# A change to a kernel

A Trainium2 kernel in Tile. Each change is traced through the code before it is run; then its result is given, and at the end why.

## The inputs

From the reference program:

~~~python
D_MODEL = 1024
BATCH = 1
SEQ = 1024
DEPTH = 2
DEC_BATCH = 8
DEC_SEQ = 4
PAST_LEN = 2048
PAGE_SIZE = 128
N_AB = (DEPTH + 1) // 2
N_ML = DEPTH // 2
A_HEADS = 8
HEAD_DIM = 64
A_WIDTH = A_HEADS * HEAD_DIM
A_BRANCHES = ((128, 1), (512, 4), (2048, 16))
A_WIN = 2048
A_STEPS = A_BRANCHES[0][0] // A_BRANCHES[0][1]
A_BLK = 128
ATTN_SCALE = HEAD_DIM ** -0.5
POOL_SIZES = (2, 4, 8, 16)
N_POOL = len(POOL_SIZES)
B_WIDTH = D_MODEL // 2
B_GROUP = B_WIDTH // N_POOL
POOL_BUF = max(POOL_SIZES) - 1
AB_IN = 3 * A_WIDTH + B_WIDTH
AB_MIX = A_WIDTH + B_WIDTH
ML_INNER = 2 * D_MODEL
ML_HEADS = 4
ML_HD = ML_INNER // ML_HEADS
ML_CONV = 4
ML_QKV_BLOCK = 4
ML_CHUNK = 64
D_FF = 4 * D_MODEL
RMS_EPS = 1e-6
LN_EPS = 1e-5
kernel_name = 'hybrid_dilated_pool_mlstm_step'
~~~

The reference program's inputs, by name, type and shape:

~~~text
x_prompt: float32 [1, 1024, 1024]
x_sample: float32 [8, 4, 1024]
cache_a_k: float32 [1, 8, 2048, 8, 64]
cache_a_v: float32 [1, 8, 2048, 8, 64]
state_pool: float32 [1, 8, 15, 512]
state_ml_C: float32 [1, 8, 4, 512, 512]
state_ml_n: float32 [1, 8, 4, 512]
state_ml_m: float32 [1, 8, 4]
state_ml_conv: float32 [1, 8, 3, 2048]
norm_mix: float32 [2, 1024]
norm_ffn: float32 [2, 1024]
norm_final: float32 [1024]
ab_w_in: float32 [1, 1024, 2048]
ab_w_pool: float32 [1, 4, 128, 128]
ab_pool_scale: float32 [1, 512]
ab_w_out: float32 [1, 1024, 1024]
ml_w_in: float32 [1, 1024, 4096]
ml_w_conv: float32 [1, 4, 2048]
ml_b_conv: float32 [1, 2048]
ml_w_q: float32 [1, 512, 4, 4]
ml_w_k: float32 [1, 512, 4, 4]
ml_w_v: float32 [1, 512, 4, 4]
ml_w_i: float32 [1, 6144, 4]
ml_b_i: float32 [1, 4]
ml_w_f: float32 [1, 6144, 4]
ml_b_f: float32 [1, 4]
ml_norm: float32 [1, 2048]
ml_skip: float32 [1, 2048]
ml_w_out: float32 [1, 2048, 1024]
ffn_w1: float32 [2, 1024, 4096]
ffn_w2: float32 [2, 4096, 1024]
~~~

## The kernel

This version passes the check below. Parts that the changes do not touch are left out, as marked.

~~~python
from contextlib import nullcontext
import numpy as np
import concourse.bass as bass
import concourse.tile as tile
from concourse import mybir
F32 = mybir.dt.float32
F32R = mybir.dt.float32r
AF = mybir.ActivationFunctionType
OP = mybir.AluOpType
PSUM = bass.MemoryType.PSUM
P = 128
D = 1024
KD = D // P
NPR = 1024
SB, ST = 8, 4
NSA = SB * ST
NT = NPR + NSA
CW = 384
# ... lines 19 to 23 left out
H, HD = 8, 64
NQT = NPR // P
# ... lines 26 to 31 left out
LC = 256
def chunks(total, width):
    return [(c, min(width, total - c)) for c in range(0, total, width)]
def weave(*steps, beat=lambda: None):
    order = sorted(((k + 0.5) / n, i) for i, (_, n) in enumerate(steps) for k in range(n))
    for _, i in order:
        next(steps[i][0], None)
        beat()
def late(n, gen):
    for _ in range(n):
        yield
    yield from gen
def steps(gen, n):
    for _ in range(n):
        next(gen, None)
def seqs(ap):
    return ap.rearrange("p (b t) -> p b t", b=SB)
class Net:
    def __init__(self, tc, a):
# ... lines 51 to 54 left out
        self.wpool = self.pool("wpool", bufs=2)
# ... lines 56 to 61 left out
        self.R = self.consts.tile([P, NT], F32, name="rstd")
# ... lines 63 to 67 left out
    def pool(self, name, bufs=1, side="left", **kw):
        cm = self.tc.tile_pool(name=name, bufs=bufs, side=side, **kw)
        p = cm.__enter__()
        self.cms.append((p, cm))
        return p
    def close(self, *pools):
        for q in pools:
            at = next(i for i, (p, _) in enumerate(self.cms) if p is q)
            self.cms.pop(at)[1].__exit__(None, None, None)
# ... lines 77 to 85 left out
    def pair(self, pool, shape, tag, bufs=1):
# ... lines 87 to 92 left out
    def wraw(self, src):
        raw = self.wpool.tile([P, 8, P], F32, name="wraw", tag="wraw", bufs=2)
        self.nc.sync.dma_start(raw, src)
        return raw
    def wparts(self, raw, n, eng, w=None):
        w = w or self.pair(self.wpool, [P, 8, P], "w", bufs=2)
        for k in chunks(8, 8 // n):
            k = slice(k[0], sum(k))
            self.split(w[0][:, k], w[1][:, k], raw[:, k], eng=eng)
        return w
    def mm3(self, ps, w, x, first=True, last=True, more=False):
        mm = self.nc.tensor.matmul
        mm(ps, w[0], x[0], start=first, stop=False, skip_group_check=more)
        mm(ps, w[0], x[1], start=False, stop=False, skip_group_check=more)
        mm(ps, w[1], x[0], start=False, stop=last, skip_group_check=more)
    def psum(self, bufs):
        self.pmm, self.tag, self.bufs = self.pool("pmm", space=PSUM), "mm", bufs
    def bank(self, width):
        return self.pmm.tile([P, 512], F32, name="mm", tag=self.tag, bufs=self.bufs)[:, :width]
    def product(self, w, x, c0, cw):
        ps = self.bank(cw)
        for _ in self.product_steps(ps, w, x, c0, cw, len(w)):
# ... lines 115 to 140 left out
    def tiles(pair, lo=0, hi=KD):
# ... lines 142 to 149 left out
    def square(self, src, m, c0, w, then=None):
# ... lines 151 to 155 left out
        else:
# ... lines 157 to 159 left out
            if m < KD - 2 or c0 + w < NT:
# ... lines 161 to 163 left out
        if m == KD - 1:
            steps = self.finish_norm(c0, w, self.parts.pop(c0))
            n = 1 if c0 + w == NT else 2
            self.after(n, lambda: (next(steps), self.after(n, lambda: then(c0, w, next(steps)) if then else next(steps))))
    def finish_norm(self, c0, n, parts, bank=None):
        nc = self.nc
        tiles = [min(t, n - P) for t, _ in chunks(n, P)]
        k = len(tiles)
        r = self.consts.tile([P, 4], F32, name="rcol", tag="rcol", bufs=2)[:, :k]
        bank = bank or (lambda: self.bank(512))
        pc = bank()
# ... lines 175 to 181 left out
        pr = bank()[:, :n]
        for i, t0 in enumerate(tiles):
            new = slice(i * P - t0, P)
# ... lines 185 to 191 left out
    def operands(self, hs, ops, k):
        tt = self.nc.vector.tensor_tensor
        def parts(i, rows):
            for c in range(2):
                self.split(ops[:, i, c, k, 0], ops[:, i, c, k, 1], hs[:, rows, c * CS:(c + 1) * CS])
                yield
        yield from parts(slice(0, 3), slice(1, 4))
# ... lines 199 to 203 left out
        yield from parts(slice(3, 7), slice(0, 4))
    def left_operands(self, raw, s):
# ... lines 206 to 208 left out
        def slot(srcs):
            self.wn ^= 1
            n = srcs.shape[1]
            w = self.wpool.tile([P, 2, 4, P], F32R, name="w", tag=f"w{self.wn}", bufs=2)
# ... lines 213 to 226 left out
    def down(self, x, de, ops, sums, take):
# ... lines 228 to 235 left out
        for mp in range(4):
            acc, out = {}, {}
            order = iter(self.ORDER)
            for n in range(4 * mp, 4 * mp + 4):
                prepare(n + 3)
                for w in ready.pop(0):
                    i = next(order)
                    for c in range(2):
                        if i == 0:
                            acc[c] = self.bank(CS)
# ... lines 246 to 255 left out
    def ffn(self, layer, x, xg, fed, plain=0, beside=None):
        nc, a = self.nc, self.a
        fp = self.pool("ffn", side="right")
        hs = [fp.tile([P, 4, HT], F32, name="hs0"), self.hs]
        rows = [[t[:, 2 * i:2 * i + 2].rearrange("p b t -> p (b t)") for i in range(2)] for t in hs]
        row0, row1 = (t.rearrange("p b t -> p (b t)") for t in hs)
        self.yo = [row0[:, i * 2 * CW:(i + 1) * 2 * CW].rearrange("p (k t) -> p k t", k=2) for i in range(2)]
        sums = [row1[:, i * 8 * P:(i + 1) * 8 * P].rearrange("p (s k c) -> p s k c", s=4, k=2) for i in range(2)]
# ... lines 264 to 276 left out
        def up(j, steps=iter(()), each=None):
            for i in range(2):
                w = self.wparts(take(), 1, nc.gpsimd)
                for c0, cw in CH:
                    ps = self.product(self.tiles(w), self.tiles(xg), c0, cw)
                    r = rows[j][i][:, c0:c0 + cw]
                    nc.vector.scalar_tensor_tensor(r, ps, 0.0, self.R[:, c0:c0 + cw], op0=OP.max, op1=OP.mult)
                    nc.scalar.activation(r, r, AF.Square)
                    next(steps, None)
# ... lines 286 to 289 left out
        def first():
            for i in range(2):
                for c0, cw in CH:
                    parts(i, rows[0][i][:, c0:c0 + cw], c0, cw)
# ... lines 294 to 298 left out
        if plain:
            pp = self.pool("plain", side="right")
            self.beside = beside = beside(pp)
            for f in range(plain):
                h = [self.pair(pp, [P, NT], "h", bufs=4) for _ in range(4)]
# ... lines 304 to 307 left out
            for _ in beside:
                pass
            self.close(pp)
        sp = self.pool("strassen", side="right")
# ... lines 312 to 315 left out
        h = [[flat[:, (2 * i + l) * NT:(2 * i + l + 1) * NT] for l in range(2)] for i in range(4)]
        wt = [[flat[:, 8 * NT + (2 * i + l) * 8 * P:][:, :8 * P].rearrange("p (k c) -> p k c", c=P) for l in range(2)] for i in range(2)]
        de = self.pool("de", space=PSUM)
# ... lines 319 to 323 left out
        up(1, first(), 2)
# ... lines 325 to 327 left out
        self.close(de, sp, fp)
    def project_into(self, x, unit, xs, fed=None, first=None, pool=None):
        cut = isinstance(xs, dict)
        for mps in ((0, 1, 2, 3),) if pool else ((0,), (1,), (2, 3)) if fed or cut else ((0,), (1,), (2,), (3,)):
            w = {mp: self.tiles(first.pop(0) if first else self.wunit(unit(mp), (pool[mp] if isinstance(pool, list) else pool) if mp < 2 else None))
# ... lines 333 to 341 left out
    def project(self, m, evac):
        w = self.tiles(self.wunit(self.a["ab_w_in"][m]))
        for c0, cw in CH:
            ps = self.bank(cw)
            yield from self.product_steps(ps, w, self.tiles(self.xg), c0, cw, 2)
            evac(c0, cw, ps)
    def outs(self, p):
        nc, a, ap = self.nc, self.a, self.ap
        own = self.own[p % 2]
        q, k = ([own.tile([P, NPR], F32R, name=f"{n}{hh}", tag=f"{n}{hh}") for hh in range(2)] for n in "qk")
        if p < 2:
            kl = own.tile([P, 2, NPR], F32R, name="kl", tag="w2" if p else "kl")
# ... lines 354 to 361 left out
        def halves(o, r, c0, cw):
            e = min(c0 + cw, NPR)
            for hh in range(2):
                own, other = (slice(i * HD, i * HD + HD) for i in (hh, 1 - hh))
                nc.scalar.activation(o[hh][own, c0:e], r[own, :e - c0], AF.Copy)
                yield r[own, :e - c0], o[hh][own, c0:e].bitcast(F32), o[hh][other, c0:e], own, e
        def q_out(c0, cw, ps):
            r = raw(cw)
            nc.vector.scalar_tensor_tensor(r, ps, HD ** -0.5, self.R[:, c0:c0 + cw], op0=OP.mult, op1=OP.mult)
            for src, hi, rest, _, _ in halves(q, r, c0, cw):
                nc.vector.tensor_tensor(rest, src, hi, op=OP.subtract)
            if c0 + cw == NT:
                s = r[:, cw - NSA:].rearrange("p (b t) -> p b t", t=ST)
                for hh in range(2):
                    rows = slice(hh * HD, hh * HD + HD)
                    o = self.qb[rows, p].rearrange("p b (t h) -> p b t h", h=H)
                    nc.gpsimd.tensor_copy(o[:, :, :, 2 * p + hh], s[rows])
        def k_out(c0, cw, ps):
# ... lines 380 to 382 left out
            for hh, (src, hi, rest, own, e) in enumerate(halves(k, r, c0, cw)):
                nc.gpsimd.tensor_copy(rest, hi)
                nc.vector.tensor_tensor(kl[hh][own, c0:e], src, hi, op=OP.subtract)
            if c0 + cw == NT:
                nc.gpsimd.tensor_copy(self.ks[:, p], r[:, cw - NSA:])
        def v_out(c0, cw, ps):
# ... lines 389 to 391 left out
            n = min(c0 + cw, NPR) - c0
# ... lines 393 to 398 left out
            g = slice(c0 // P, (c0 + n) // P)
# ... lines 400 to 404 left out
    def softmax(self, pool, pr, scores, mask):
        nc = self.nc
        st = pool.tile([P, 6], F32, name="st", tag="st", bufs=4)
        for i, (s, c0, c1) in enumerate(scores):
# ... lines 409 to 412 left out
        nc.scalar.activation(pr, pr, AF.Exp, bias=st[:, 3:4], accum_out=st[:, 4:5])
        nc.vector.reciprocal(st[:, 5:6], st[:, 4:5])
        nc.vector.tensor_scalar(pr, pr, st[:, 5:6], None, op0=OP.mult)
    def attend(self):
        nc, ap = self.nc, self.ap
        def scores(p, hh, i):
            q, k, kl, _ = self.qkv[p]
            n = (i + 1) * P
            ss = []
            for c0, cw in chunks(n, 512):
# ... lines 423 to 427 left out
            self.softmax(ap, pr, ss, self.mask[:, NPR - n:])
# ... lines 429 to 480 left out
        c0, cw = CH[c]
        sums = self.prs[c % 2][:, :2 * cw].rearrange("p (m t) -> p m t", m=2)
# ... lines 483 to 501 left out
    def begin(self):
        nc = self.nc
        def unit(m, w=None):
            raw = self.wpool.tile([P, 8, P], F32, name="wraw", tag="wraw", bufs=2)
# ... lines 506 to 515 left out
        for c, (c0, cw) in enumerate(CH):
            done = []
            for i, w in enumerate(ws):
                ps = self.bank(cw) if i < 2 else self.pat.tile([P, 512], F32, name="s", tag="s", bufs=3)[:, :cw]
                steps(self.product_steps(ps, w, self.tiles(self.xg), c0, cw, 8), 1)
# ... lines 521 to 526 left out
            for ps, (_, f) in zip(done, outs):
                f(c0, cw, ps)
    def attention(self):
        self.ap = self.pool("attn", side="right")
        self.pat = self.pool("pat", space=PSUM)
        self.own = [self.pool("pair", side="right"), self.ap]
        self.mask = self.ap.tile([P, NPR], F32, name="mask")
# ... lines 534 to 538 left out
        self.close(self.own[0])
        kp = self.pool("cache", side="right")
        self.uin = self.pool("uin")
        pmm = self.pmm
        scores = self.sample_scores(kp, lambda: [pmm.tile([P, 512], F32, name="mm", tag="mm", bufs=2)[:, :w] for w in (512, NSLOT - 512)])
        self.pmm, self.tag, self.bufs = self.pat, "s", 3
# ... lines 545 to 547 left out
        steps(scores, 1)
        self.close(kp, self.pat, self.ap, pmm)
# ... lines 550 to 567 left out
    def sample_values(self, sp):
# ... lines 569 to 571 left out
        for g in range(2):
# ... lines 573 to 584 left out
            for kt in range(8):
# ... lines 586 to 588 left out
                for b4 in range(4):
                    rows = slice(32 * b4, 32 * b4 + 32)
                    nc.tensor.matmul(po[rows], prt[:P if kt < 7 else NSA, kt, rows], vc[:, b4] if kt < 7 else self.vs,
# ... lines 592 to 599 left out
            for hh in range(2):
                rows = slice(hh * HD, (hh + 1) * HD)
                nc.vector.tensor_copy(ao[rows], pa[rows, :, hh])
            c0 = NPR + g * 16
            nc.sync.dma_start(self.att[:, :, c0:c0 + 16].rearrange("a p t -> p a t"), ao)
    def pool_input(self, g):
        nc, W = self.nc, PB + NPR
# ... lines 607 to 610 left out
        def enter(c0, cw, ps):
            e = min(c0 + cw, NPR) - c0
            nc.vector.tensor_tensor(U[:, PB + c0:PB + c0 + e], ps[:, :e], self.R[:, c0:c0 + e], op=OP.mult)
            if e < cw:
                nc.vector.tensor_tensor(us[:, :, PB:], seqs(ps[:, e:]), seqs(self.R[:, NPR:]), op=OP.mult)
# ... lines 616 to 621 left out
    def pool_mixer(self, up, b):
# ... lines 623 to 631 left out
        W = PB + NPR
        def group(g):
# ... lines 634 to 636 left out
            def out(c0, cw, ps):
                if enter:
                    enter(c0, cw, ps)
                e = min(c0 + cw, NPR) - c0
# ... lines 641 to 643 left out
                for _ in range(g + 1):
# ... lines 645 to 648 left out
                if c0 == 0:
                    i = lead
                    first = cur[:, lead:2 * lead]
                    nc.vector.tensor_tensor(first, first, corr[:, :lead], op=OP.mult)
                    nc.vector.tensor_tensor(first, first, U[:, PB:PB + lead], op=OP.subtract)
                ph = [t[:, :cw] for t in self.pair(up, [P, CW], "ph", bufs=3)]
# ... lines 655 to 660 left out
                self.split(ph[0][:, :e], ph[1][:, :e], cur[:, lead:lead + e])
                if e < cw:
                    self.split(seqs(ph[0][:, e:]), seqs(ph[1][:, e:]), cs)
                self.after(4, lambda f=mapped: f(c0, cw, ph))
            def mapped(c0, cw, ph, g=g):
                ps = self.bank(cw)
                self.mm3(ps, [t[:, g] for t in wp], ph)
# ... lines 668 to 671 left out
        for g, other in ((2, 3), (1, None), (0, None)):
            other = group(other) if other else iter(())
            for i, _ in enumerate(group(g)):
# ... lines 675 to 680 left out
    def open_stream(self):
        self.sp = self.pool("sums")
        self.hs = self.sp.tile([P, 4, HT], F32, name="hs")
        sums = self.hs.rearrange("p b t -> p (b t)")
        self.ss, self.sq = sums[:, :NT], [sums[:, NT + i * CW:NT + (i + 1) * CW] for i in range(2)]
        self.xp = self.pool("xp")
        self.x = self.xp.tile([P, KD, NT], F32, name="x")
# ... lines 688 to 690 left out
    def even_layer(self):
        nc, a, tc = self.nc, self.a, self.tc
        dram = self.dram = self.pool("dram", space=bass.MemoryType.DRAM)
        self.att = dram.tile([4, P, NT], F32, name="att")
        keep = self.pool("keep", side="right")
# ... lines 696 to 701 left out
        self.xgp = self.pool("xg0")
        self.xg = self.pair(self.xgp, [P, KD, NT], "xg")
        self.attention()
        self.psum(4)
        hl = self.pool("hl", side="right")
        b = [self.pair(hl, [P, NT], "hl", bufs=4) for _ in range(4)]
        self.pss = self.pool("pss", space=PSUM)
        sv = self.pool("values", side="right")
        up = self.pool("means")
        weave((self.pool_mixer(up, b), 40), (late(2, self.sample_values(sv)), 19))
        self.close(up, self.uin, sv, self.pss)
# ... lines 713 to 715 left out
        self.project_into(self.x, lambda mp: a["ab_w_out"][1, mp], b[::-1], first=w)
        ain = self.pool("ain", side="right")
        ar = [ain.tile([P, NT], F32, name="ar", tag="ar", bufs=4) for _ in range(4)]
        al = [self.pair(hl, [P, NT], "hl", bufs=4) for _ in range(4)]
        for p in range(4):
            nc.sync.dma_start(ar[p], self.att[p])
        for c0, cw in CH:
# ... lines 723 to 726 left out
        self.close(ain, hl, keep, self.pmm)
        self.psum(4)
    def gate_weights(self, gp, wif, gw, m):
# ... lines 730 to 732 left out
        ps = self.bank(16)
# ... lines 734 to 737 left out
    def up_project(self, keep):
        nc, a = self.nc, self.a
        ph = self.pool("phase1", side="right")
        self.psum(3)
        pgp = self.pool("pgate", space=PSUM)
        pgate = pgp.tile([P, 512], F32, name="pgate")
        gws = [ph.tile([P, 2, 32], F32, name=f"gw{i}") for i in range(2)]
        for t in gws:
            nc.gpsimd.memset(t, 0.0)
        pv = self.pool("pv", space=PSUM)
        hsel = ph.tile([36, 4, P], F32, name="hself")
        nc.sync.dma_start(hsel, a["hsel"])
        nc.gpsimd.tensor_copy(self.hsel, hsel)
        wif = ph.tile([P, 3, 16, 8], F32, name="wif")
        nc.sync.dma_start(wif, a["w_if"])
        conv0 = ph.tile([P, 16, SB, 3], F32, name="conv0")
        nc.sync.dma_start(conv0, a["state_conv"])
        pconv = ph.tile([P, 16, 3], F32, name="pconv")
        sconv = ph.tile([P, 16, SB, 3], F32, name="sconv")
        W = 3 + NPR
        n = W + SB * 7
        def project(m):
            w = self.tiles(self.wunit(a["ml_w_in"][m]))
            ext = ph.tile([P, n], F32, name="ext", tag="ext", bufs=2)
# ... lines 762 to 764 left out
            for c0, cw in CH:
                ps = self.bank(cw)
                yield from self.product_steps(ps, w, self.tiles(self.xg), c0, cw, 2)
                self.tick()
                e = min(c0 + cw, NPR)
                nc.vector.tensor_tensor(ext[:, 3 + c0:3 + e], ps[:, :e - c0], self.R[:, c0:e], op=OP.mult)
                if e < c0 + cw:
                    nc.vector.tensor_tensor(es[:, :, 3:], seqs(ps[:, e - c0:]), seqs(self.R[:, NPR:]), op=OP.mult)
            gw = gws[m % 2]
            self.gate_weights(ph, wif, gw, m)
            xh = self.pair(ph, [P, NT], "xm")
            xs = es[:, :, 3:]
            self.split(xh[0][:, :NPR], xh[1][:, :NPR], ext[:, 3:W], eng=nc.gpsimd)
            self.split(seqs(xh[0][:, NPR:]), seqs(xh[1][:, NPR:]), xs, eng=nc.gpsimd)
            nc.gpsimd.tensor_copy(pconv[:, m], ext[:, W - 3:W])
            nc.gpsimd.tensor_copy(sconv[:, m], es[:, :, 4:])
            ca = ph.tile([P, n], F32, name="ca", tag="ca", bufs=2)
            o = n - 3
            k = self.chan[:, m]
            nc.vector.tensor_scalar(ca[:, :o], ext[:, :o], k[:, 0:1], k[:, 4:5], op0=OP.mult, op1=OP.add)
            for j in (1, 2, 3):
                nc.vector.scalar_tensor_tensor(ca[:, :o], ext[:, j:j + o], k[:, j:j + 1], ca[:, :o], op0=OP.mult, op1=OP.add)
            sg = ph.tile([P, n], F32, name="sg", tag="sg")
            nc.scalar.activation(sg[:, :o], ca[:, :o], AF.Sigmoid)
            nc.vector.tensor_tensor(ca[:, :o], ca[:, :o], sg[:, :o], op=OP.mult)
            nc.sync.dma_start(self.cad[m], ca[:, :NPR])
            cs = seqs(ca[:, W:])[:, :, :ST]
            nc.gpsimd.tensor_copy(seqs(self.cas[:, m]), cs)
            self.made = m, gw, xh, ((1, ext[:, 3:W], xs), (0, ca[:, :NPR], cs))
        def follow(m, gw, xh, streams):
            wv = ph.tile([P, P], F32, name="wv", tag="wv", bufs=2)
            nc.sync.dma_start(wv, a["w_v"][m])
            wp = ph.tile([P, 2, P], F32R, name="wvp", tag="wvp", bufs=2)
            self.split(wp[:, 0], wp[:, 1], wv)
            vt = ph.tile([P, NQT, P], F32, name="vt", tag="vt", bufs=2)
            cols = slice(m * P, (m + 1) * P)
            def natural(out, t0, n, w):
                ps = pv.tile([P, 2, 2, P], F32, name="pv", tag="pv", bufs=2)[:w, :n]
                for j in range(n):
                    hi, lo = (t[:, t0 + j * P:t0 + j * P + w] for t in xh)
                    nc.tensor.matmul(ps[:, j].rearrange("p s c -> p (s c)"), hi, wp.rearrange("p s c -> p (s c)"), start=True, stop=False,
                                     skip_group_check=True)
                    nc.tensor.matmul(ps[:, j, 0], lo, wp[:, 0], start=False, stop=True, skip_group_check=True)
                half = ph.tile([P, 2, P], F32, name="half", tag="half", bufs=2)[:w, :n]
                nc.scalar.activation(half, ps[:, :, 1], AF.Copy)
                nc.vector.tensor_tensor(out, ps[:, :, 0], half, op=OP.add)
            for g in range(4):
                natural(vt[:, 2 * g:2 * g + 2], 2 * g * P, 2, P)
                yield
            nc.sync.dma_start(self.vd[:NPR, cols].rearrange("(j p) c -> p j c", p=P), vt)
            vs = ph.tile([NSA, 1, P], F32, name="vst", tag="vst", bufs=2)
            natural(vs, NPR, 1, NSA)
            nc.sync.dma_start(self.vd[NPR:, cols], vs[:, 0])
            yield
            for s, prompt, samples in streams:
                for i in range(4):
                    nc.tensor.matmul(pgate[32 * i:32 * i + 32, :LC], gw[:, s], prompt[:, i * LC:(i + 1) * LC], start=m == 0 and s == 1,
                                     stop=m == 15 and s == 0, skip_group_check=True)
                yield
            for i, (s, _, samples) in enumerate(streams):
                nc.tensor.matmul(pgate[32 * i:32 * i + 32, LC:LC + NSA], gw[:, s], samples, start=False, stop=m == 15,
                                 skip_group_check=True)
            yield
        def outer(m):
            w = self.tiles(self.wunit(a["ml_w_in"][16 + m]))
            so = self.sop.tile([P, NT], F32, name="so", tag="so")
            for c0, cw in CH:
                ps = self.product(w, self.tiles(self.xg), c0, cw)
                nc.vector.tensor_tensor(so[:, c0:c0 + cw], ps, self.R[:, c0:c0 + cw], op=OP.mult)
                if c0 + cw == NT:
                    nc.scalar.activation(so, so, AF.Sigmoid)
                    nc.sync.dma_start(self.sod[m], so[:, :NPR])
                    nc.gpsimd.tensor_copy(self.sos[:, m], so[:, NPR:])
                yield
        rest = (None for m in range(16) for _ in outer(m))
        left = 15
        for m in range(16):
            weave((project(m), 13), *([(late(3, follow(*self.made)), 11)] if m else []))
            if m:
                steps(rest, (48 - left) * m // 15 - (48 - left) * (m - 1) // 15)
            else:
                self.close(self.sp)
                self.sop = self.pool("sop")
        steps(rest, 3)
        steps(follow(*self.made), 8)
        nc.sync.dma_start(a["o_pconv"], pconv)
        nc.sync.dma_start(a["o_sconv"], sconv)
# ... lines 852 to 881 stand in the diff
        g8 = gp.tile([P, NT], F32, name="g8")
        nc.scalar.activation(g8[:, :LC], pgate[:, :LC], AF.Copy)
        nc.scalar.activation(g8[:64, LC:LC + NSA], pgate[:64, LC:LC + NSA], AF.Copy)
        ig, lf, mx = (gp.tile([4, NT], F32, name=n) for n in ("ig", "lf", "mx"))
        bs = g8[:4]
        comb = gp.tile([P, 36], F32, name="comb")
        nc.sync.dma_start(comb, a["comb"])
        bias = gp.tile([36, 1], F32, name="bif")
        nc.sync.dma_start(bias, a["b_if"])
        m0 = gp.tile([4, SB], F32, name="m0")
        nc.sync.dma_start(m0, a["state_m"])
        Q = gp.tile([P, NT], F32, name="Q")
        nc.gpsimd.memset(Q, 1.0)
        self.urow = keep.tile([36, NT], F32R, name="urow")
        nc.gpsimd.memset(self.urow.bitcast(F32), 0.0)
        yield
# ... lines 898 to 904 stand in the diff
        nc.vector.scalar_tensor_tensor(mx, lf, -1.0, lf, op0=OP.mult, op1=OP.max)
# ... lines 906 to 915 stand in the diff
            if t:
                tt(bss[:, :, t], bss[:, :, t - 1], lfs[:, :, t], op=OP.add)
            tt(mxs[:, :, t], mxs[:, :, t - 1] if t else m0, lfs[:, :, t], op=OP.add)
            tt(mxs[:, :, t], mxs[:, :, t], igs[:, :, t], op=OP.max)
        nc.sync.dma_start(a["o_pm"], mx[:, NPR - 1:NPR])
# ... lines 921 to 930 stand in the diff
        nc.gpsimd.tensor_copy(prev[0][:, 1:], mx[:, :NPR].rearrange("p (c t) -> p c t", t=LC)[:, :-1, LC - 1])
        nc.gpsimd.tensor_copy(prev[1], m0)
        sc = gp.tile([4, 12], F32, name="sc")
        at = 0
        for (cols, n, L), pm in zip(groups, prev):
            uv, wv = (r[:, cols].rearrange("p (c t) -> p c t", t=L) for r in (u, w))
            q0, q1 = (Q[i:i + 4, cols].rearrange("p (c t) -> p c t", t=L) for i in (0, 32))
            tt(q0, uv, pm[:, :, None].to_broadcast([4, n, L]), op=OP.add)
            tt(q1, wv, uv[:, :, L - 1:].to_broadcast([4, n, L]), op=OP.add)
            tt(sc[:, at:at + n], uv[:, :, L - 1], pm, op=OP.add)
            at += n
        nc.vector.tensor_scalar(Q[64:68], mx, -1.0, None, op0=OP.mult)
        nc.vector.tensor_copy(Q[96:100], w)
        yield
        self.nat = keep.tile([P, 9, 4, 4], F32, name="nat")
        for g0 in (0, 4, 8):
            ps = self.bank(512)
            k = min(4, 9 - g0)
            rows = P if g0 < 8 else NSA
            for j in range(k):
                t0 = (g0 + j) * P
                nc.tensor.transpose(ps[:rows, j * P:(j + 1) * P], Q[:, t0:t0 + rows], self.ident)
            pq = ps[:rows, :k * P].rearrange("p (j q r) -> p j q r", q=4, r=32)
            for j in range(k):
                nc.scalar.activation(self.nat[:rows, g0 + j, :3], pq[:, j, :3, :4], AF.Exp)
            nc.scalar.activation(self.nat[:rows, g0:g0 + k, 3], pq[:, :, 3, :4], AF.Copy)
        ps = self.bank(48)
        for h in range(4):
            nc.tensor.matmul(ps[:, h * 12:(h + 1) * 12], self.hsel[:4, h].bitcast(F32), sc, start=True, stop=True)
        nc.scalar.activation(self.sc, ps.rearrange("p (h c) -> p h c", h=4), AF.Exp)
        self.scn = keep.tile([SB, 4], F32, name="scn")
        ps = self.bank(4)
        nc.tensor.transpose(ps[:SB], sc[:, 4:], self.ident[:4, :4])
        nc.scalar.activation(self.scn, ps[:SB], AF.Exp)
    def xbank(self):
        return self.px.tile([P, 512], F32, name="x", tag="x", bufs=3)
# ... lines 967 to 973 stand in the diff
        v = hp.tile([P, 4], F32, name="lv", tag="lv", bufs=2)[:rows]
        sts = []
        for s, (num, den, em) in enumerate(parts):
            st = hp.tile([P, 16], F32, name="ln", tag="ln", bufs=4)[:rows]
            sts.append(st)
            for i in range(2):
                nc.vector.bn_stats(st[:, 6 * i:6 * i + 6], num[:, i])
            nc.vector.scalar_tensor_tensor(st[:, 14:15], den, -1.0, den, op0=OP.mult, op1=OP.max)
            nc.vector.bn_aggr(st[:, 12:14], st[:, :12])
            nc.vector.tensor_tensor(st[:, 14:15], st[:, 14:15], em, op=OP.max)
            nc.vector.tensor_tensor(st[:, 15:16], st[:, 14:15], st[:, 14:15], op=OP.mult)
            nc.vector.scalar_tensor_tensor(v[:, s:s + 1], st[:, 15:16], 1e-5, st[:, 13:14], op0=OP.mult, op1=OP.add)
        nc.gpsimd.tensor_tensor(v[:, 2:2 + n], v[:, :n], self.mhalf[:rows, :n], op=OP.pow)
        yield
        for s, (st, (num, _, _)) in enumerate(zip(sts, parts)):
            nc.vector.scalar_tensor_tensor(st[:, 14:15], st[:, 12:13], -1.0, v[:, 2 + s:3 + s], op0=OP.mult, op1=OP.mult)
            nc.scalar.activation(hns[s].rearrange("p (s e) -> p s e", s=2), num, AF.Identity, scale=v[:, 2 + s:3 + s], bias=st[:, 14:15])
        yield
    def gated(self, h, hn, rows, sca, so, dst):
        nc = self.nc
        pt = self.xbank() if self.px else self.bank(512)
        for d in range(4):
            nc.tensor.transpose(pt[:, d * rows:(d + 1) * rows], hn[:, d * P:(d + 1) * P], self.ident[:rows, :rows])
        for d in range(4):
            nc.vector.scalar_tensor_tensor(sca[:, d], pt[:, d * rows:(d + 1) * rows], self.chan[:, 4 * h + d, 6:7], sca[:, d],
                                           op0=OP.mult, op1=OP.add)
        nc.gpsimd.tensor_tensor(sca, sca, so, op=OP.mult)
        nc.sync.dma_start(dst.rearrange("d p t -> p d t"), sca)
    def head_load(self, h, c):
        nc, hx = self.nc, self.hx
        heads = slice(4 * h, 4 * h + 4)
        ca = self.ho.tile([P, 4, LC], F32, name="ca", tag="ca", bufs=3)
        nc.sync.dma_start(ca, self.cad[heads, :, c * LC:(c + 1) * LC].rearrange("d p t -> p d t"))
        raws = []
        for i in range(2 if c == 0 else 0):
            raws.append(hx.tile([P, 4, P], F32, name="wqk", tag="wqk", bufs=2))
            nc.sync.dma_start(raws[-1], self.a["w_qk"][i, h])
        yield
        ch = self.pair(hx, [P, 4, LC], "ch")
        with self.tc.issue_after(self.mark.ins) if self.mark else nullcontext():
            for d, eng in ((slice(0, 2), nc.vector), (slice(2, 4), nc.gpsimd)):
                self.split(ch[0][:, d], ch[1][:, d], ca[:, d], eng=eng)
            if raws:
                self.wqk = [self.pair(hx, [P, 4, P], f"wp{i}") for i in range(2)]
            for w, raw in zip(self.wqk, raws):
                self.split(w[0], w[1], raw, eng=nc.gpsimd)
        self.loaded[4 * h + c] = ca, ch
        yield
    def head_chunk(self, h, c):
        nc, hx = self.nc, self.hx
        t0 = c * LC
        ca, ch = self.loaded.pop(4 * h + c)
        q, k = self.pair(hx, [P, 4, LC], "q", bufs=2), self.pair(hx, [P, 4, LC], "k")
        kf = hx.tile([P, 4, LC], F32, name="kf", tag="kf")
        for w in self.wqk:
            for d2 in (0, 2):
                ps = self.xbank().rearrange("p (d t) -> p d t", d=2)
                for d in range(2):
                    self.mm3(ps[:, d], [t[:, d2 + d] for t in w], [t[:, d2 + d] for t in ch])
                if w is self.wqk[0]:
                    self.split(q[0][:, d2:d2 + 2], q[1][:, d2:d2 + 2], ps)
                else:
                    f, hi, lo = (t[:, d2:d2 + 2] for t in (kf, *k))
                    nc.scalar.activation(f, ps, AF.Copy, scale=MHD ** -0.5)
                    nc.vector.tensor_copy(hi, f)
                    nc.vector.tensor_tensor(lo, f, hi.bitcast(F32), op=OP.subtract)
                yield
        def values():
            va = self.vaug[(4 * h + c) % 2]
            for r in range(2):
                vr = self.hc.tile([P, 512], F32, name="vr", tag="vr", bufs=2)
                nc.sync.dma_start(vr, self.vd[t0 + r * P:t0 + (r + 1) * P, h * MHD:(h + 1) * MHD])
                self.split(*(t[:, r, :, :256] for t in va), vr.rearrange("p (s e) -> p s e", s=2), eng=nc.gpsimd)
            return va
        va = self.hc and values()
        hb = self.hb
        ub = self.xbank()[:, :LC]
        nc.tensor.matmul(ub, self.hsel[:, h], self.urow[:, t0:t0 + LC], start=True, stop=True)
        e = hb.tile([P, 384], F32, name="e", tag="e")
        w0, w1 = (self.nat[:, 2 * c + r, 3, h:h + 1] for r in range(2))
        nc.vector.tensor_tensor(e[:, :P], ub[:, :P], self.causal, op=OP.add)
        nc.vector.tensor_tensor(e[:, LC:], ub[:, P:], self.causal, op=OP.add)
        nc.scalar.activation(e[:, P:LC], ub[:, P:], AF.Exp, bias=w0)
        nc.scalar.activation(e[:, :P], e[:, :P], AF.Exp, bias=w0)
        nc.scalar.activation(e[:, LC:], e[:, LC:], AF.Exp, bias=w1)
        yield
        ps = self.xbank()
        for r, o, s0 in ((0, ps[:, :LC], 0), (1, ps[:, LC:384], P)):
# ... lines 1062 to 1064 left out
        A = self.pair(hb, [P, 384], "A", bufs=2)
        self.split(A[0], A[1], e, eng=nc.gpsimd)
        yield
        kn = self.pair(hb, [P, 2, MHD], "kn")
        for r in range(2):
            ps = self.xbank().rearrange("p (d c) -> p d c", d=4)
# ... lines 1071 to 1082 left out
    def head_out(self, h, c):
        nc, hp = self.nc, self.hc
# ... lines 1085 to 1123 left out
        for s in range(2):
            num = self.ho.tile([P, 2, 258], F32, name="num", tag="num", bufs=2)
            for half in range(2):
                ps = self.nbank()[:, :258]
                for r in range(s + 1):
                    b0 = LC if r else s * P
# ... lines 1130 to 1137 left out
    def head_end(self, h, c):
        nums, sca = self.nums.pop(4 * h + c)
        so = self.ho.tile([P, 4, LC], F32, name="so", tag="so")
        self.nc.sync.dma_start(so, self.sod[4 * h:4 * h + 4, :, c * LC:(c + 1) * LC].rearrange("d p t -> p d t"))
        hns = [self.ho.tile([P, 512], F32, name="hn", tag="hn", bufs=2) for _ in range(2)]
        yield from self.normalise([(num[:, :, :256], num[:, 0, 256:257], self.nat[:, 2 * c + s, 2, h:h + 1]) for s, num in enumerate(nums)],
                                  P, hns)
        for s, hn in enumerate(hns):
            cols = slice(c * LC + s * P, c * LC + (s + 1) * P)
            self.gated(h, hn, P, sca[:, :, s * P:(s + 1) * P], so[:, :, s * P:(s + 1) * P], self.yd[4 * h:4 * h + 4, :, cols])
            yield
    def sample_heads(self):
        nc, a, hp = self.nc, self.a, self.hc
        qk = [self.hb.tile([P, 16, NSA], F32, name=f"sqk{i}") for i in range(2)]
        for h in range(4):
            ps = [self.sbank()[:, :P] for _ in range(2)]
            for i in range(2):
                raw = self.hx.tile([P, 4, P], F32, name="wqk", tag="wqk", bufs=2)
# ... lines 1156 to 1174 left out
                ahead.append(hp.tile([P, 4, MHD], F32, name="c0", tag="c0", bufs=3))
# ... lines 1176 to 1179 left out
        for h in range(4):
            heads = slice(4 * h, 4 * h + 4)
# ... lines 1182 to 1187 left out
            nc.sync.dma_start(vs, self.vd[NPR:, h * MHD:(h + 1) * MHD])
# ... lines 1189 to 1192 left out
            ps = self.sbank()
# ... lines 1194 to 1197 left out
            ps = self.sbank()
# ... lines 1199 to 1211 left out
            ub = self.sbank()
            nc.tensor.matmul(ub[:NSA, :NSA], self.hsel[:, h, :NSA], self.urow[:, NPR:], start=True, stop=True)
            e = hp.tile([NSA, NSA], F32, name="se", tag="se")
            nc.vector.tensor_tensor(e, ub[:NSA, :NSA], smask, op=OP.add)
            nc.scalar.activation(e, e, AF.Exp, bias=nat[:, 3])
            yield
            ps = self.sbank()
# ... lines 1219 to 1225 left out
            ps = self.sbank()
# ... lines 1227 to 1230 left out
            acc = self.px.tile([P, 512], F32, name="acc", tag="acc", bufs=1)
# ... lines 1232 to 1242 left out
            ps = self.sbank()
            nc.tensor.matmul(ps[:NSA], self.fold, four, start=True, stop=True)
            nc.scalar.activation(num, ps[:NSA], AF.Copy, scale=nat[:, 0])
            yield
            ps = self.sbank()
            nc.tensor.matmul(ps[:NSA], e3, v3, start=True, stop=True)
            nc.vector.tensor_tensor(num, ps[:NSA], num, op=OP.add)
            yield
            ps = self.sbank()
            nc.tensor.matmul(ps[:NSA, :1], e, self.ones[:NSA, :1], start=True, stop=True)
            nc.vector.scalar_tensor_tensor(st[:, 1:2], st[:, 0:1], nat[:, 0], ps[:NSA, :1], op0=OP.mult, op1=OP.add)
            hn = hp.tile([NSA, MHD], F32, name="shn", tag="svs")
            yield from self.normalise([(num.rearrange("p (s e) -> p s e", s=2), st[:, 1:2], nat[:, 2])], NSA, [hn])
            sca = hp.tile([P, 4, NSA], F32, name="ssca", tag="ssca", bufs=1)
            for d in range(4):
                nc.scalar.activation(sca[:, d], self.cas[:, 4 * h + d], AF.Copy, scale=self.chan[:, 4 * h + d, 5:6])
            self.gated(h, hn, NSA, sca, self.sos[:, heads], self.yd[heads, :, NPR:])
            yield
    def memories(self, fp):
        nc, a = self.nc, self.a
        pool = self.pool("pc", space=PSUM)
        def place(t, i):
            return t[i // 2 % SB, i // 16].rearrange("(d p) e -> p d e", p=P)[:, i % 2 * 2:i % 2 * 2 + 2]
        def load(i):
            ahead.append(fp.tile([P, 2, MHD], F32, name="c0", tag="c0", bufs=4))
            nc.sync.dma_start(ahead[-1], place(a["state_C"], i))
        ahead = []
        for i in range(3):
            load(i)
        for i in range(8 * SB):
            h, b = i // 16, i // 2 % SB
            if i % 16 == 0:
                w3 = fp.tile([96, MHD], F32, name="w3", tag="w3")
                nc.sync.dma_start(w3, self.wvd[h, :, 0])
                v3f = fp.tile([96, MHD], F32, name="v3f", tag="v3f")
                v3 = fp.tile([96, MHD], F32R, name="v3", tag="v3")
                nc.sync.dma_start(v3f, self.wvd[h, :, 1])
                nc.vector.tensor_copy(v3, v3f)
            if i % 2 == 0:
                wb = fp.tile([96, MHD], F32R, name="wb", tag="wb", bufs=3)
                nc.scalar.activation(wb, w3, AF.Copy, scale=self.rows3[:, b:b + 1])
            c0 = ahead.pop(0)
            for d in range(2):
                ps = pool.tile([P, 512], F32, name="pc", tag="pc", bufs=2)
                nc.tensor.matmul(ps, wb[:, (i % 2 * 2 + d) * P:(i % 2 * 2 + d + 1) * P], v3, start=True, stop=True)
                nc.vector.scalar_tensor_tensor(c0[:, d], c0[:, d], self.sc[:, h, 4 + b:5 + b], ps, op0=OP.mult, op1=OP.add)
                yield
            nc.sync.dma_start(place(a["o_sC"], i), c0)
            if i + 3 < 8 * SB:
                load(i + 3)
        yield
        self.close(pool)
    def mlstm(self, first):
        nc, a = self.nc, self.a
        hc = self.hc = self.pool("heads_c")
        self.vaug = [self.pair(hc, [P, 2, 2, 258], f"va{i}") for i in range(2)]
        for hi, lo in self.vaug:
            for t, c0, value in ((hi, 256, 1.0), (hi, 257, 0.0), (lo, 256, 0.0), (lo, 257, 0.0)):
                nc.gpsimd.memset(t[:, :, :, c0:c0 + 1].bitcast(F32), value)
        self.pn = hc.tile([P, 4, 4], F32, name="pn")
        steps(first, 5)
        load = self.head_load(0, 1)
        steps(load, 1)
        steps(first, 4)
        steps(load, 1)
        samples = self.sample_heads()
        order = [(h, c) for h in range(4) for c in range(4)]
        self.nums = {}
        for i, t in enumerate(order):
            side = [(late(4, self.head_chunk(*order[i + 1])), 13)] if i < 15 else []
            if i < 14:
                side.append((late(12, self.head_load(*order[i + 2])), 14))
            if i:
                side.append((self.head_end(*order[i - 1]), 8))
            if i == 15:
                wr = self.ho.tile([P, 8, P], F32, name="wr", tag="ca", bufs=3)
                nc.sync.dma_start(wr, a["ml_w_out"][0, 0])
            weave((self.head_out(*t), 18 if t[1] else 14), (samples, 5), *side, beat=self.tick)
        steps(samples, 200)
        self.settle()
        ys = [(0, self.ho.tile([P, 4, LC], F32, name="y0", tag="ca", bufs=3)), (LC, self.ho.tile([P, 4, CW - LC], F32, name="y1", tag="y1"))]
# ... lines 1324 to 1330 stand in the diff
        nc, a = self.nc, self.a
        ds = {n: self.dram.tile(s, F32, name=n) for n, s in (
            ("cad", [16, P, NPR]), ("sod", [16, P, NPR]), ("vd", [NT, 16 * P]), ("yd", [16, P, NT]), ("xd", [P, KD, NT]),
            ("wvd", [4, 96, 2, MHD]))}
        self.cad, self.sod, self.vd, self.yd, xd, self.wvd = (ds[n] for n in ("cad", "sod", "vd", "yd", "xd", "wvd"))
        for c0, cw in CH:
            nc.sync.dma_start(xd[:, :, c0:c0 + cw], self.x[:, :, c0:c0 + cw])
        self.close(self.xp, self.pmm)
        keep = self.pool("keep1", side="right")
        self.chan = keep.tile([P, 16, 7], F32, name="chan")
        nc.sync.dma_start(self.chan, a["chan"])
        self.hsel = keep.tile([36, 4, P], F32R, name="hsel")
        self.causal = keep.tile([P, P], F32, name="causal")
        nc.sync.dma_start(self.causal, a["causal"])
        self.cas, self.sos = (keep.tile([P, 16, NSA], F32, name=n) for n in ("cas", "sos"))
        left, wr, early = self.mlstm(self.up_project(keep))
        self.wpool = self.pool("wpool2", bufs=2)
        self.psum(6)
        self.open_stream()
        yp = self.pool("yin")
        for i in range(5):
            self.after(i + 1, lambda: next(left, None))
        for h in range(4):
            w = [self.wunit(a["ml_w_out"][h, 0]) if h else self.wparts(wr, 2, nc.vector)]
            ys = {}
            for c0, cw in CH:
                if c0 + cw == NT:
                    w.append(self.wunit(a["ml_w_out"][h, 1]))
                y = [z[:, :, :cw] for z in self.pair(yp, [P, 4, CW], "yh", bufs=4)]
                if h or c0:
                    t = yp.tile([P, 4, CW], F32, name="yr", tag="yr", bufs=2)[:, :, :cw]
                    nc.sync.dma_start(t, self.yd[4 * h:4 * h + 4, :, c0:c0 + cw].rearrange("d p t -> p d t"))
                    got = [(0, t)]
                else:
                    got = early
                for d in ([[0], [1], [2], [3]] if h == 0 else [range(4)]):
                    d = slice(d[0], d[-1] + 1)
                    for t0, t in got:
                        self.split(*(z[:, d, t0:t0 + t.shape[2]] for z in y), t[:, d])
                ys[c0] = self.tiles(y, 0, 4)
            if h == 0:
                self.load_stream(xd)
            self.project_into(self.x, lambda mp: a["ml_w_out"][h, mp], ys,
                              (lambda m, c0, cw: self.feed(self.x[:, m, c0:c0 + cw], self.xg, 3, m, c0, cw)) if h == 3 else None, w)
            if h == 0:
                self.close(self.ho, keep)
                self.xgp = self.pool("xg2", side="right")
                self.xg = self.pair(self.xgp, [P, KD, NT], "xg")
        self.close(yp)
    def last(self, m, c0, cw):
        nc = self.nc
        self.square(self.x[:, m, c0:c0 + cw], m, c0, cw, self.write_out)
    def write_out(self, c0, cw, pr):
        nc = self.nc
        end = c0 + cw == NT
        def two(k):
            self.nyo += 1
            y = self.yo[self.nyo % 3][:, :, :cw]
            for i in range(2):
                x, gain = self.x[:, k + i, c0:c0 + cw], self.gains[:, 4, k + i:k + i + 1]
                if end and k >= KD - 2:
                    nc.scalar.activation(y[:, i], x, AF.Copy, scale=gain)
                    nc.gpsimd.tensor_tensor(y[:, i], y[:, i], self.R[:, c0:c0 + cw], op=OP.mult)
                else:
                    nc.vector.scalar_tensor_tensor(y[:, i], x, gain, pr if end else self.R[:, c0:c0 + cw], op0=OP.mult, op1=OP.mult)
            nc.sync.dma_start(self.a["o_y"][:, k:k + 2, c0:c0 + cw], y)
        for k in range(0, KD, 2):
            if end:
                two(k)
            else:
                self.after(k, lambda k=k: two(k))
    def run(self):
        self.even_layer()
        self.ffn(0, self.x, self.xg, lambda m, c0, cw: self.feed(self.x[:, m, c0:c0 + cw], self.xg, 2, m, c0, cw))
        self.odd_layer()
        self.ffn(1, self.x, self.xg, self.last, 3, self.memories)
        self.close(*[p for p, _ in self.cms[::-1]])
def lay(i):
# ... lines 1409 to 1414 left out
    def cols(w):
        return c(w.reshape(8, P, -1, P).transpose(2, 1, 0, 3))
    def rows(w):
        return c(w.reshape(-1, 4, P, 4, 2, P).transpose(0, 3, 2, 4, 1, 5)).reshape(-1, 4, P, 8, P)
    o["ab_w_in"] = cols(i["ab_w_in"][0])
    wo = i["ab_w_out"][0].reshape(2, 4, P, 1024)
    o["ab_w_out"] = rows(np.stack([wo[0], wo[1, ::-1]]).reshape(1024, 1024))
    o["ffn_w1"] = np.stack([cols(w) for w in i["ffn_w1"]])
    o["ffn_w2"] = np.stack([rows(w) for w in i["ffn_w2"]])
# ... lines 1424 to 1454 left out
    o["ml_w_in"] = cols(i["ml_w_in"][0])
    o["ml_w_out"] = rows(i["ml_w_out"][0])
# ... lines 1457 to 1470 left out
    comb = np.zeros((P, 36), np.float32)
    for r in range(P):
        if r % 32 < 8:
            comb[r, r % 4 + (32 if r % 8 > 3 else 0)] = 1
    o["comb"] = comb
# ... lines 1476 to 1526 left out
~~~

## The check

Each version is built for the chip and then run in the instruction-level simulator with its race detector on. The run must end, and the outputs must be finite and agree with the reference within bounds. A version can fail by a data race, a semaphore race, a deadlock, NaN or inf, wrong values, a read of memory that it has not written, or a refusal by the build. The simulator fills memory that was never written with NaN and refuses most reads of bytes that still belong to an earlier tile. Tile gives a tile its slot at its first write; tiles of one tag take their slots in the order in which the code first writes them, while other ready work may be reordered; a deadlock over slots is found when the kernel is built. The race detector takes semaphore waits and drains, with what follows from them, as order. Queue order serves between TensorE's matmuls and transposes, except in the row-tile case below; on another engine it does not order a compute instruction's write after an earlier compute instruction's read, whatever the distance. It also counts as data races, when nothing orders them, two engines on one PSUM bank and 32-partition quadrant, reads included; two matmuls from different row tiles of one tiling mode into one bank and quadrant; and two Pool instructions in which different Q7 cores both read or both write the same 16 partitions, the cores being counted from each operand's start partition. A wait on an engine's compute instruction covers its earlier compute instructions. Most reads of SBUF or PSUM bytes last written under another tensor's name are refused, padding included.

## Change 1, to the kernel above

~~~diff
--- before.py
+++ after.py
@@ -852,30 +852,29 @@
         gp = self.pool("gates")
         gates = self.gates(keep, gp, pgate)
         next(gates)
-        self.close(pv, pgp, self.pmm, ph)
-        self.px = self.pmm = self.pool("px", bufs=2, space=PSUM)
-        self.tag, self.bufs = "nq", 3
+        self.close(pv, pgp, ph)
+        self.px = self.pool("px", side="right", space=PSUM)
         self.ho, self.hx = (self.pool(n, side="right") for n in ("heads_o", "heads_x"))
         self.hc = None
         self.chunk, self.loaded, self.mark = {}, {}, None
         steps(self.head_load(0, 0), 2)
         steps(rest, 1)
-        steps(gates, 1)
         first = self.head_chunk(0, 0)
-        for _ in range(4):
+        for i in range(8):
+            steps(gates, 1)
             steps(rest, 1)
-            steps(first, 1)
-        steps(rest, 2)
+            steps(first, 1 if 0 < i < 5 else 0)
+        steps(rest, 1)
         steps(gates, 1)
         steps(rest, 1)
-        steps(gates, 1)
         self.close(gp)
         self.hb = self.pool("heads_b", side="right")
         for _ in range(4):
             steps(rest, 1)
             steps(first, 1)
         steps(rest, 16)
-        self.close(self.sop, self.xgp, self.wpool)
+        self.close(self.sop, self.xgp, self.wpool, self.pmm)
+        self.pq = self.pool("pq", space=PSUM)
         return first
     def gates(self, keep, gp, pgate):
         nc, a = self.nc, self.a
@@ -898,7 +897,9 @@
         for c0 in range(0, NT, LC):
             rows, cols = (slice(c0 // 8, c0 // 8 + 32), slice(0, LC)) if c0 < NPR else (slice(0, 64), slice(LC, LC + NSA))
             cw = cols.stop - cols.start
-            ps = self.bank(cw)
+            if c0 == NPR:
+                yield
+            ps = (self.sbank() if c0 == 3 * LC else self.xbank())[:, :cw]
             nc.tensor.matmul(ps[:36], comb[rows], g8[rows, cols], start=True, stop=True)
             nc.scalar.activation(ig[:, c0:c0 + cw], ps[:4], AF.Identity, bias=bias[:4])
             nc.scalar.activation(lf[:, c0:c0 + cw], ps[32:36], AF.Identity, bias=bias[32:36])
@@ -906,10 +907,13 @@
         nc.scalar.activation(mx, mx, AF.Exp, scale=-1.0)
         nc.scalar.activation(mx, mx, AF.Ln, bias=1.0)
         nc.vector.scalar_tensor_tensor(lf, lf, 0.0, mx, op0=OP.min, op1=OP.subtract)
+        yield
         tt = nc.vector.tensor_tensor
         for c0 in range(0, NPR, LC):
             nc.vector.tensor_tensor_scan(bs[:, c0:c0 + LC], Q[:4, c0:c0 + LC], lf[:, c0:c0 + LC], 0.0, OP.mult, OP.add)
+        yield
         nc.vector.tensor_tensor_scan(mx[:, :NPR], lf[:, :NPR], ig[:, :NPR], 0.0, OP.add, OP.max)
+        yield
         igs, lfs, bss, mxs = (seqs(r[:, NPR:]) for r in (ig, lf, bs, mx))
         nc.vector.tensor_copy(bss[:, :, 0], lfs[:, :, 0])
         for t in range(ST):
@@ -921,10 +925,12 @@
         sm = gp.tile([4, SB], F32, name="sm")
         nc.gpsimd.tensor_copy(sm, mxs[:, :, ST - 1])
         nc.sync.dma_start(a["o_sm"], sm)
+        yield
         w, u = ig, lf
         tt(w, ig, bs, op=OP.subtract)
         tt(u, bs, mx, op=OP.subtract)
         self.split(self.urow[:4], self.urow[32:36], u)
+        yield
         groups = [(slice(0, NPR), NPR // LC, LC), (slice(NPR, NT), SB, ST)]
         prev = [gp.tile([4, n], F32, name=f"prev{i}") for i, (_, n, _) in enumerate(groups)]
         nc.gpsimd.memset(prev[0][:, :1], 0.0)
@@ -967,7 +973,7 @@
     def sbank(self):
         return self.px.tile([P, 512], F32, name="xs", tag="xs", bufs=1)
     def nbank(self):
-        return self.px.tile([P, 512], F32, name="nq", tag="nq", bufs=3)
+        return self.pq.tile([P, 512], F32, name="nq", tag="nq", bufs=3)
     def normalise(self, parts, rows, hns=None):
         nc, hp = self.nc, self.ho
         n = len(parts)
@@ -1324,7 +1330,7 @@
         for c0, t in ys:
             nc.sync.dma_start(t, self.yd[:4, :, c0:c0 + t.shape[2]].rearrange("d p t -> p d t"))
         nc.sync.dma_start(a["o_pn"], self.pn)
-        self.close(hc, self.hb, self.hx, self.px)
+        self.close(hc, self.hb, self.hx, self.px, self.pq)
         self.px = None
         return self.head_end(3, 3), wr, ys
     def odd_layer(self):
~~~

### Trace

1. The hunks in order.
- Hunk 1: `self.pmm` (tag "mm", `bufs` 3) stays open past `close(pv, pgp, ph)`. `px` becomes its own right-side PSUM pool. `self.tag, self.bufs` stay "mm", 3. The `steps` counts on `gates`, `rest` and `first` change. `pmm` closes after `steps(rest, 16)`, then PSUM pool `pq` opens.
- Hunk 2: a `yield` before the sample block of `gates`. The `comb` products move from `self.bank` to `xbank` (tag "x") and, at `c0 == 768`, to `sbank` (tag "xs").
- Hunks 3 and 4: five more `yield`s in `gates`.
- Hunk 5: `nbank` takes tag "nq" from `pq`.
- Hunk 6: `mlstm` closes `pq` after `px`.

2. Do the PSUM banks fit? PSUM has 8 banks. Before the first close: mm 3, `pgate` 1, pv 2 (`[P,2,2,P]` fp32 is 2048 bytes, `bufs=2`), total 6. `px` holds x 3, xs 1, acc 1, total 5. After the change `pmm` 3 plus `px` 5 is 8. After `pmm` closes, `pq` 3 plus `px` 5 is 8. The old `px` held nq 3, x 3, xs 1, acc 1, also 8. Both phases land exactly on the limit.

3. Is the close order legal? On the left PSUM side the opening order is `pmm`, `pgp`, `pv`; `close(pv, pgp, ...)` pops the top two and leaves `pmm` in the first three banks. `px` goes to the right side and takes the other five, which include the three of `pgp` and `pv`. `pmm` is alone on the left when it closes, and `pq` takes its place. In hunk 6 `px` and `pq` are each alone on their side. `psum(6)` opens only after both are closed. The two `g8` copies out of `pgate` stand before the first `yield`, so they are traced by `next(gates)` before `close(pv, pgp, ph)`.

4. How many steps does `gates` need? Step 1 is `next(gates)`, ending after the `urow` memset. The loop gives steps 2 to 9, and the following `steps(gates, 1)` gives step 10.
- Step 2 (i=0): c0 = 0, 256, 512, 768, ending at the `yield` for `c0 == NPR`.
- Step 3 (i=1): the c0 = 1024 block and the log-sigmoid into `lf`.
- Step 4: the `bs` scans. Step 5: the `mx` scan. Step 6 (i=4): sample recurrences, `o_pm`, `o_sm`.
- Step 7 (i=5): `w`, `u`, the split into `urow`. Step 8 (i=6): `Q` and `sc`.
- Step 9 (i=7): `nat`, `self.sc`, `scn`, end of the generator. Step 10 does nothing, since `steps` uses `next(gen, None)`.
All of `gates` is traced before `self.close(gp)`.

5. Is `rest` drained before `pmm` and `wpool` close? It yields 16 × 3 = 48 times, `CH` having widths 384, 384, 288. The main loop takes (48 − 15) × 15 // 15 = 33, then 3 more, 36. The new code takes 1 + 8 + 1 + 1 = 11, reaching 47, then 4 + 16 more. The generator ends well before the close.

6. Does `first` read `urow` or `nat` too early? It steps at i = 1, 2, 3, 4: four steps, the q and k products (two weights × `d2` in 0, 2), the same four as before. The line `nc.tensor.matmul(ub, self.hsel[:, h], self.urow[:, t0:t0 + LC], ...)` is in step 5 of `first`, which runs in `for _ in range(4)`. By then `self.hb` exists, `urow` was written at gates step 7 and `nat` at step 9. `self.hc` is still None, so `values()` is skipped. `mlstm` receives `first` after 8 steps, unchanged.

7. Can tag "x" deadlock? Allocation order with 3 slots: c0 = 0, 256, 512 take three tiles, c0 = 768 takes the xs slot. The c0 = 1024 tile is the fourth x and needs the first released; its readers are the two activations traced directly after its matmul, which need only `bias` and `comb` from DMA. The four tiles of `first` each have their readers traced before the next `yield`. No x tile is held across a `yield`, so each wait points backwards in trace order. The xs tile is read at once and next used in `sample_heads`.

8. Are the moved matmuls safe across row tiles? `comb[rows]` starts at partitions 0, 32, 64, 96 with 32 rows: four row tiles, each writing `ps[:36]`. The Trainium skill, page PSUM — Partial Sum Buffer, states that two TensorE writes from different row tiles of one tiling mode into one bank and quadrant collide. The three x tiles may share a slot over time, but a slot is handed on only after the ScalarE reads of the earlier tile, and those reads wait on the earlier matmul, so the later matmul is ordered behind it. The fourth uses xs, a separate bank. The c0 = 1024 matmul has 64 rows and reuses an x slot under the same release chain. Shapes: `[:, :cw]` with cw 256 or 32 of a 512-wide tile; `start=True` on each, and only partitions 0 to 3 and 32 to 35 are read, all written.

9. Do the first writes into `px` collide with the old `pgate` or pv banks? The c0 = 0 matmul reads `g8[0:32, 0:256]`, written by the first copy out of `pgate`. The second copy, of `pgate[:64, LC:LC + NSA]`, is not a data input of it. The order comes from `self.close(pv, pgp, ph)` standing before `self.pool("px", ...)`: a tile's release depends on all its accessors, and the new tile takes the bank after that release. The same holds for the pv reads in `natural` and for `pq` following `close(..., self.pmm)`.

10. Does tag "mm" with 3 slots serve both `outer` and gates step 9? `outer` reads its `ps` in the `tensor_tensor` before its `yield`. Step 9 takes five banks (g0 = 0, 4, 8, then 48 wide, then 4 wide), each read by activations before the next is taken. No cycle forms.

11. Is `self.bank` called after `pmm` closes? `gated` uses `xbank` while `self.px` is set; after `self.px = None`, `head_end(3, 3)` runs under `psum(6)`. The printed head code uses `xbank`, `sbank`, `nbank`. Parts of `head_chunk`, `head_out` and `sample_heads` are left out, so further callers cannot be listed. `nbank` is called in `head_out`, after `pq` opens.

12. Weighing. Banks total 8 in both phases, step counts cover every generator, and SBUF pools open and close at the same points. The riskiest new access is the `comb` matmul into `px` banks just vacated by `pgate` and pv, closed by `self.close(pv, pgp, ph)` ahead of the `px` pool; next is the row-tile reuse of tag "x", closed by the activations reading each `ps`. The forecast is a pass.

Verdict before the run: it passes the check (chance of passing: 80 in 100).

### Result

The version passed the check. It also gave the right result on a Trainium2 chip.

## Why change 1 passed

A near version failed with a data race:

~~~text
PsumBankConflict: PSUM bank conflict (core 0): PE WRITE(x_15788) and the earlier PE WRITE(x_15788) both use PSUM bank 3, partitions 0-31, and nothing orders them: the earlier instruction is PE instruction #10116 and engine PE is only synchronized with PE instructions through #10095. PSUM collision: two Tensor Engine matmuls from different row tiles (stationary operands at SBUF partitions 0 and 32, tiling mode 32x64) write the same PSUM bank quadrant (partitions 0-35 and 0-35) without ordering. The PE array runs different row tiles of one tiling mode concurrently; on trn2 this is NRT error 1004 (PSUM_COLLISION) at 4 or more fp32 columns per matmul and silently wrong sums at 1-2 columns.
[cut]
~~~

From that version to this one:

~~~diff
--- before.py
+++ after.py
@@ -861,8 +861,8 @@
         steps(rest, 1)
         first = self.head_chunk(0, 0)
-        for i in range(7):
+        for i in range(8):
             steps(gates, 1)
             steps(rest, 1)
-            steps(first, 1 if i < 4 else 0)
+            steps(first, 1 if 0 < i < 5 else 0)
         steps(rest, 1)
         steps(gates, 1)
@@ -895,11 +895,13 @@
         nc.gpsimd.memset(self.urow.bitcast(F32), 0.0)
         yield
-        for c0, n in chunks(NT, 2 * LC):
-            ps = self.xbank()[:, :n]
-            for t, cw in chunks(n, LC):
-                rows, cols = (slice((c0 + t) // 8, (c0 + t) // 8 + 32), slice(0, LC)) if c0 < NPR else (slice(0, 64), slice(LC, LC + NSA))
-                nc.tensor.matmul(ps[:36, t:t + cw], comb[rows], g8[rows, cols], start=True, stop=True)
-            nc.scalar.activation(ig[:, c0:c0 + n], ps[:4], AF.Identity, bias=bias[:4])
-            nc.scalar.activation(lf[:, c0:c0 + n], ps[32:36], AF.Identity, bias=bias[32:36])
+        for c0 in range(0, NT, LC):
+            rows, cols = (slice(c0 // 8, c0 // 8 + 32), slice(0, LC)) if c0 < NPR else (slice(0, 64), slice(LC, LC + NSA))
+            cw = cols.stop - cols.start
+            if c0 == NPR:
+                yield
+            ps = (self.sbank() if c0 == 3 * LC else self.xbank())[:, :cw]
+            nc.tensor.matmul(ps[:36], comb[rows], g8[rows, cols], start=True, stop=True)
+            nc.scalar.activation(ig[:, c0:c0 + cw], ps[:4], AF.Identity, bias=bias[:4])
+            nc.scalar.activation(lf[:, c0:c0 + cw], ps[32:36], AF.Identity, bias=bias[32:36])
         nc.vector.scalar_tensor_tensor(mx, lf, -1.0, lf, op0=OP.mult, op1=OP.max)
         nc.scalar.activation(mx, mx, AF.Exp, scale=-1.0)
~~~

The version holds. The easiest place to break is the `comb` products in `gates`. Their operands `comb[rows]` start at partitions 0, 32, 64 and 96, which makes four row tiles, and each writes `ps[:36]`. The Trainium skill, page PSUM — Partial Sum Buffer, states that TensorE writes from different row tiles of one tiling mode into one bank and quadrant collide; the message states the same rule.

The near version took one `ps = self.xbank()[:, :n]` per 512 columns and ran `for t, cw in chunks(n, LC)` into it. On the first trip, t = 0 uses rows 0 to 31 and t = 256 uses rows 32 to 63, back to back in one tile. That matches the message: one name `x_15788` for both writes, bank 3, stationary operands at partitions 0 and 32, output partitions 0-35. The columns are disjoint, but the bank and quadrant are shared.

This version takes a new tile for every matmul: `ps = (self.sbank() if c0 == 3 * LC else self.xbank())[:, :cw]`. Live tiles sit in separate banks, and a reused slot waits for the two activations that read the earlier tile, which wait on its matmul. The kernel before the change was protected likewise, by `ps = self.bank(cw)` inside the loop.

The trace in hindsight. Step 8 decided it: it named the four row tiles and the collision rule and closed the risk by one tile per matmul, with slot reuse behind the activations. Step 12 ranked this second, below the reuse of the `pgate` and pv banks; the near version failed on the row tiles. Step 3 rested on a guess about which banks each side takes, step 5 on `CH` widths that are left out, step 11 on left-out head code. The passing build and run do not confirm those details, but they show that none of them makes a fault, that the PSUM tiles fit the 8 banks, and that the reuse of banks after `self.close(pv, pgp, ph)` is ordered.

When a change moves or merges matmuls of one tiling mode whose stationary operands start at different 32-partition offsets and whose outputs share a quadrant, check that each one writes its own PSUM tile, or that something orders them, such as a read of that tile by another engine between them or an explicit drain of TensorE; disjoint columns of one bank do not separate them.
